# A change to a kernel

A Trainium2 kernel in Tile for eight cores. Each change is traced through the code before it is run; then its result is given, and at the end why.

## The inputs

From the reference program:

~~~python
D_MODEL = 1024
BATCH = 1
SEQ = 1024
DEPTH = 1
N_BRANCHES = 4
MIX_W = D_MODEL // 4
N_GROUPS = 4
GROUP_W = MIX_W // N_GROUPS
POOL_WINDOWS = (2, 4, 8, 16)
SHORT_CONV_K = 3
CONFORMER_CONV_K = 31
CHUNK = 128
COL_POOL = 0
COL_SCONV = MIX_W
COL_CONF = 4 * MIX_W
COL_GMLP = 6 * MIX_W
COL_GATE = 8 * MIX_W
IN_COLS = COL_GATE + N_BRANCHES * D_MODEL
MEM_LEN = 256
N_XA_HEADS = 4
XA_HEAD_DIM = D_MODEL // N_XA_HEADS
N_EXPERTS = 16
N_EXPERT_GROUPS = 4
EXPERTS_PER_GROUP = N_EXPERTS // N_EXPERT_GROUPS
GROUP_SCORE_TOPK = 2
TOP_K = 2
D_EXPERT = D_MODEL // 4
ALPHA = (2 * DEPTH) ** 0.25
BETA = (8 * DEPTH) ** -0.25
LN_EPS = 1e-5
kernel_name = 'hybrid_gated_pool_conv_gmlp_xattn_grouped_moe'
~~~

The reference program's inputs, by name, type and shape, before any split over the cores:

~~~text
x: bfloat16 [1, 1024, 1024]
mem: bfloat16 [1, 256, 1024]
w_in: bfloat16 [1, 1024, 6144]
b_gate: bfloat16 [1, 4096]
pool_w: bfloat16 [1, 4, 64, 64]
pool_scale: bfloat16 [1, 256]
sc_conv_w: bfloat16 [1, 3, 256]
cf_conv_w: bfloat16 [1, 31, 256]
cf_ln_g: bfloat16 [1, 256]
cf_ln_b: bfloat16 [1, 256]
gm_ln_g: bfloat16 [1, 256]
gm_ln_b: bfloat16 [1, 256]
gm_ws: bfloat16 [1, 4, 128, 128]
gm_bs: bfloat16 [1, 4, 128]
w_branch: bfloat16 [1, 4, 256, 1024]
w_out: bfloat16 [1, 1024, 1024]
ln1_g: bfloat16 [1, 1024]
ln1_b: bfloat16 [1, 1024]
xa_wq: bfloat16 [1, 1024, 1024]
xa_wkv: bfloat16 [1, 1024, 2048]
xa_wo: bfloat16 [1, 1024, 1024]
ln2_g: bfloat16 [1, 1024]
ln2_b: bfloat16 [1, 1024]
router_w: bfloat16 [1024, 16]
router_b: bfloat16 [16]
moe_w_gu: bfloat16 [1, 16, 1024, 512]
moe_w_down: bfloat16 [1, 16, 256, 1024]
ln3_g: bfloat16 [1, 1024]
ln3_b: bfloat16 [1, 1024]
~~~

## The kernel

This version passes the check below.

~~~python
import numpy as np
from contextlib import ExitStack
import concourse.bass as bass
from concourse import mybir
from concourse.libnrt import PhysicalAddress, get_dma_mask_from_physical, logical_to_physical_core_id
from concourse.kernels.custom_comms.operand import DstId, remote_transfer
from concourse.replica_groups import get_hbm_peer
F32 = mybir.dt.float32
I32 = mybir.dt.int32
BF16 = mybir.dt.bfloat16
ACT = mybir.ActivationFunctionType
ALU = mybir.AluOpType
AX = mybir.AxisListType
POOL = mybir.EngineType.Pool
FB = [mybir.EngineType.PE, mybir.EngineType.DVE, mybir.EngineType.Activation, mybir.EngineType.SP]
NCORES = 8
TOK = 128
D = 1024
HALO = 32
TH = TOK + HALO
TP = TH + TOK
NE = 16
CAP = 48
EPS = 1e-5
ALPHA = 2.0 ** 0.25
A2 = 2.0 * ALPHA
GROUPS = [list(range(8))]
def input_shard_spec():
    return {}
def _tables():
    import ml_dtypes
    per = np.ones((8, 128, 35), np.float32)
    for h in range(2):
        for p in range(128):
            win = (2, 4, 8, 16)[h * 2 + p // 64]
            per[:, p, h * 17 + 16] = 1.0 / win
            for t in range(16):
                per[0, p, h * 17 + t] = win / min(t + 1, win)
    per[0, :, 34] = 0.0
    tri = np.zeros((128, 128), np.float32)
    for t in range(128):
        tri[:t, t] = 1.0
        tri[t, t] = -128.0
    iota = np.tile(np.arange(CAP, dtype=np.float32) - 128.0, (128, 1))
    low = np.tile((np.triu(np.ones((4, 4), np.float32)) * 2.0 ** -126).reshape(1, 16), (128, 1))
    ident = np.eye(128, dtype=np.float32)
    hi = np.float32(ml_dtypes.bfloat16(A2))
    lo = np.float32(A2) - hi
    cst = np.concatenate([ident, ident * hi, ident * lo, tri, iota, low], axis=1).astype(ml_dtypes.bfloat16)
    return per, cst
def _phys(lg, slot):
    return logical_to_physical_core_id(lg, slot, trn_type="TRN2")
def kernel(tc, ins, outs):
    nc = tc.nc
    out = outs[0]
    V = nc.vector
    per_np, cst_np = _tables()
    per_d = nc.inline_tensor(per_np, name="per_tab")
    cst_d = nc.inline_tensor(cst_np, name="cst_tab")
    x = ins["x"][0]
    w_in = ins["w_in"][0].rearrange("(k p) n -> p k n", p=128)
    def wview(ap):
        return ap.rearrange("(k p) n -> p k n", p=128)
    def after(dma, dep):
        tc.add_manual_dep(dma.ins, dep.ins.name,
                          mybir.DependencyInfo(mybir.DependencyClass.Sync, mybir.DependencyReason.DATA),
                          reason="load order")
    def pair_send(cc, sem, dst, src):
        for arm in tc.SwitchCoreId([POOL], n=128):
            peer = get_hbm_peer(arm.pa)
            cc.remote_dma_fused([remote_transfer(dst_ids=[DstId(rid=peer.peer_routing_id, pnc=peer.peer_pid)],
                                                 dma_engine_mask=peer.peer_dma_mask, remote_sem=sem.sem, src=src, dst=dst)])
        cc.wait_inc(sem, 16, acquire=[dst])
    pid = nc.sync.partition_id()
    half = nc.sync.snap(pid % 2)
    prow = nc.sync.snap((pid + 7) % 8)
    peer = nc.sync.snap((pid + 1 + (pid % 2) * 6) % 8)
    with (
        tc.sbuf_pool(name="const", bufs=1) as cp,
        tc.sbuf_pool(name="wts", bufs=1) as wp,
        tc.sbuf_pool(name="act", bufs=1) as ap,
        tc.sbuf_pool(name="small", bufs=3) as sp,
        tc.psum_pool(name="ps", bufs=4) as ps,
        tc.psum_pool(name="psb", bufs=4) as psb,
        ExitStack() as ctx,
    ):
        def pst(shape, dt=F32):
            return ps.tile(shape, dt, tag="ps", name="ps")
        def pe_warm(n):
            p_ = pst([128, 512])
            for _ in range(n):
                nc.tensor.matmul(p_[:], lhsT=ident, rhs=cst[:, 0:512], start=True, stop=True)
        def pbk(n=512):
            return psb.tile([128, n], F32, tag="pb", name="pb")
        early = ExitStack()
        ep = early.enter_context(tc.sbuf_pool(name="early", bufs=1))
        es = early.enter_context(tc.sbuf_pool(name="esm", bufs=2))
        xo = ap.tile([128, D], BF16, name="xo")
        xh = ep.tile([HALO, D], BF16, name="xh")
        xp = ep.tile([128, D], BF16, name="xp")
        per = cp.tile([128, 35], F32, name="per")
        cst = cp.tile([128, 528 + CAP], BF16, name="cst")
        vr1 = cp.tile([68, 128], BF16, name="vr1")
        bgr = cp.tile([16, 128], BF16, name="bgr")
        vr2 = cp.tile([10, 128], BF16, name="vr2")
        vr3 = cp.tile([32, 128], BF16, name="vr3")
        ident, idhi, idlo, tri, iota = (cst[:, 0:128], cst[:, 128:256], cst[:, 256:384], cst[:, 384:512],
                                        cst[:, 512:512 + CAP])
        low = cst[:, 512 + CAP:528 + CAP]
        ws_in = cp.tile([128, 4, 128], BF16, name="ws_in")
        pw_in = cp.tile([128, 2, 64], BF16, name="pw_in")
        gmrow = cp.tile([1, 512], BF16, name="gmrow")
        memt = ep.tile([128, 2, D], BF16, name="memt")
        wk = ep.tile([128, 8, 128], BF16, name="wk")
        wv = ep.tile([128, 8, 128], BF16, name="wv")
        kvw = wview(ins["xa_wkv"][0])
        wout = wp.tile([128, 8, D], BF16, name="wout", tag="wout")
        wq = wp.tile([128, 8, D], BF16, name="wq", tag="wq")
        kv = ap.tile([128, 8, 512], BF16, name="kv")
        brP = ap.tile([128, 4, 2, 128], BF16, name="brP")
        mgR = ap.tile([128, 4, 128], BF16, name="mgR")
        l1b = cp.tile([128, 2, D], BF16, name="l1b")
        wbr = ep.tile([128, 4, 2, 512], BF16, name="wbr")
        def v128(ap_):
            return ap_.rearrange("(r c) -> r c", c=128)
        def load_in(c0, parts=1):
            t = ep.tile([128, 8, 512], BF16, name="w%d" % c0, tag="w%d" % c0)
            n = 8 // parts
            for q in range(parts):
                nc.sync.dma_start(out=t[:, q * n:q * n + n, :], in_=w_in[:, q * n:q * n + n, c0:c0 + 512])
            return t
        def load_gate(b, dep=None):
            t = ep.tile([128, 8, 512], BF16, name="wg%d" % b, tag=("wg0", "wg1", "w1024", "w1536")[b])
            d = nc.sync.dma_start(out=t[:], in_=w_in[:, :, bass.ds(half * 512 + (2048 + b * 1024), 512)])
            if dep is not None:
                after(d, dep)
            return t
        vpos = {"cf": 0, "sc": 62, "bg": 68, "cf_ln_g": 0, "cf_ln_b": 2, "pool_scale": 4, "gm_bs": 6,
                "ln1_g": 10, "ln1_b": 18, "ln2_g": 26, "ln2_b": 34}
        def vcol(nm, i):
            return vc2[:, vpos[nm] + i:vpos[nm] + i + 1]
        def scw(i):
            return vc1[:, 62 + i:63 + i]
        def rstd_of(mv, eps):
            ve = sp.tile([128, 1], F32, tag="ve", name="ve")
            V.tensor_scalar(ve[:], mv[:, 1:2], eps, None, ALU.add)
            rs = sp.tile([128, 1], F32, tag="rs", name="rs")
            nc.gpsimd.tensor_tensor(rs[:], ve[:], mhalf[:], ALU.pow)
            return rs
        cca = ctx.enter_context(ExitStack())
        ordered = ctx.enter_context(ExitStack())
        ordered.enter_context(tc.manual_schedule(engines={mybir.EngineType.PE, mybir.EngineType.DVE,
                                                          mybir.EngineType.Activation, mybir.EngineType.SP}))
        nc.scalar.dma_start(out=cst[:], in_=cst_d[:, :])
        nc.scalar.dma_start(out=vr1[0:62, :], in_=ins["cf_conv_w"][0].rearrange("k (h c) -> (k h) c", c=128))
        nc.scalar.dma_start(out=vr1[62:68, :], in_=ins["sc_conv_w"][0].rearrange("k (h c) -> (k h) c", c=128))
        nc.sync.dma_start(out=xh[:], in_=x[bass.ds(prow * TOK + (TOK - HALO), HALO), :])
        nc.sync.dma_start(out=xo[:], in_=x[bass.ds(pid * TOK, TOK), :])
        nc.sync.dma_start(out=per[:], in_=per_d[bass.ds(pid, 1), :, :].rearrange("a p t -> (a p) t"))
        w_cf = load_in(1024, 2)
        nc.sync.dma_start(out=bgr[:],
                          in_=ins["b_gate"][0].rearrange("(b h r c) -> h b r c", b=4, h=2, c=128)[bass.ds(half, 1)]
                          .rearrange("a b r c -> (a b) r c"))
        w_gm = load_in(1536)
        w_s2 = load_in(512)
        w_s1 = load_in(0)
        nc.sync.dma_start(out=xp[:], in_=x[bass.ds(peer * TOK, TOK), :])
        wgt = [load_gate(0)]
        nc.sync.dma_start(out=memt[:], in_=ins["mem"][0].rearrange("(a p) d -> p a d", p=128))
        for nm, n in (("cf_ln_g", 2), ("cf_ln_b", 2), ("pool_scale", 2)):
            nc.gpsimd.dma_start(out=vr2[vpos[nm]:vpos[nm] + n, :], in_=v128(ins[nm][0]))
        nc.gpsimd.dma_start(out=vr2[6:10, :], in_=ins["gm_bs"][0])
        nc.gpsimd.dma_start(out=ws_in[:], in_=ins["gm_ws"][0].rearrange("g t s -> t g s"))
        nc.gpsimd.dma_start(out=pw_in[:], in_=ins["pool_w"][0].rearrange("(h q) c d -> (q c) h d", q=2))
        nc.gpsimd.dma_start(out=gmrow[:, 0:256], in_=ins["gm_ln_g"][:, :])
        nc.gpsimd.dma_start(out=gmrow[:, 256:512], in_=ins["gm_ln_b"][:, :])
        ones1 = cp.tile([1, 128], BF16, name="ones1")
        V.memset(ones1[:], 1.0)
        mhalf = cp.tile([128, 1], F32, name="mhalf")
        V.memset(mhalf[:], -0.5)
        bd = cp.tile([128, 2, 128], BF16, name="bd")
        V.memset(bd[:], 0.0)
        warm = cp.tile([1, 1], F32, name="warm")
        nc.scalar.activation(warm[:], mhalf[0:1, :], ACT.Gelu_apprx_tanh)
        vps = pst([128, 68], BF16)
        nc.tensor.transpose(vps[:], vr1[0:68, :], ident[:68, :68])
        cfb = cp.tile([128, 62], BF16, name="cfb")
        nc.scalar.copy(cfb[:], vps[:, 0:62])
        vc1 = cp.tile([128, 68], F32, name="vc1")
        V.tensor_copy(vc1[:], vps[:])
        xT = ap.tile([128, 8, TP], BF16, name="xT")
        V.tensor_scalar(xh[:], xh[:], per[:HALO, 34:35], None, ALU.mult)
        for k in range(0, 8, 4):
            p1 = pst([128, 4, TH], BF16)
            for j in range(4):
                nc.tensor.transpose(p1[:, j, HALO:TH], xo[:, bass.ts(k + j, 128)], ident)
            for j in range(4):
                nc.tensor.transpose(p1[:, j, 0:HALO], xh[:, bass.ts(k + j, 128)], ident[:HALO, :HALO])
            if k:
                nc.scalar.copy(xT[:, k:k + 4, 0:TH], p1[:])
            else:
                V.tensor_copy(xT[:, k:k + 4, 0:TH], p1[:])
        diag = ep.tile([128, 62, 128], BF16, name="diag")
        nc.gpsimd.tensor_tensor(diag[:, 36:62, :], ident.rearrange("p (o c) -> p o c", o=1).to_broadcast([128, 26, 128]),
                                cfb[:, 36:62].rearrange("p (k o) -> p k o", o=1).to_broadcast([128, 26, 128]), ALU.mult)
        for k in range(24):
            V.tensor_scalar(diag[:, k, :], ident, vc1[:, k:k + 1], None, ALU.mult)
        cc = cca.enter_context(tc.collective(replica_groups=GROUPS, shared_outs=[kv[:], brP[:], mgR[:]], sems=3))
        s_kv, s_br, s_mg = cc.sems
        last_mm = [None]
        def proj2(wt, c, n=TH):
            p_ = pst([128, 2, n])
            for h in range(2):
                for k in range(8):
                    last_mm[0] = nc.tensor.matmul(p_[:, h, :], lhsT=wt[:, k, c + h * 128:c + h * 128 + 128],
                                                  rhs=xT[:, k, TH - n:TH], start=k == 0, stop=k == 7)
            return p_
        pb = proj2(w_cf, 256)
        pa = proj2(w_cf, 0)
        th = ep.tile([128, 2, TH], F32, name="th")
        nc.scalar.activation(th[:], pb[:], ACT.Tanh, scale=0.5)
        z = ep.tile([128, 2, TH], BF16, name="z")
        V.scalar_tensor_tensor(z[:], th[:], 1.0, pa[:], ALU.add, ALU.mult)
        for k in range(24, 36):
            V.tensor_scalar(diag[:, k, :], ident, vc1[:, k:k + 1], None, ALU.mult)
        puv = pst([128, 512])
        for k in range(8):
            nc.tensor.matmul(puv[:], lhsT=xT[:, k, HALO:TH], rhs=w_gm[:, k, :], start=k == 0, stop=k == 7)
        uv = ep.tile([128, 512], F32, name="uv")
        nc.scalar.activation(uv[:], puv[:], ACT.Gelu_apprx_tanh)
        st2 = sp.tile([128, 6], F32, tag="st", name="st")
        mv2 = sp.tile([128, 2], F32, tag="mv", name="mv")
        V.bn_stats(st2[:], uv[:, 256:512])
        V.bn_aggr(mv2[:], st2[:])
        rs2 = rstd_of(mv2, EPS)
        pcv = pst([128, 256])
        for h in range(2):
            for k in range(31):
                nc.tensor.matmul(pcv[:, h * 128:(h + 1) * 128], lhsT=z[:, h, 2 + k:2 + k + 128],
                                 rhs=diag[:, k * 2 + h, :], start=k == 0, stop=k == 30)
        pcg = proj2(w_s2, 256)
        got_s2 = last_mm[0]
        after(nc.sync.dma_start(out=wk[:], in_=kvw[:, :, bass.ds(pid * 128, 128)]), got_s2)
        after(nc.sync.dma_start(out=wv[:], in_=kvw[:, :, bass.ds(pid * 128 + 1024, 128)]), got_s2)
        wgt.append(load_gate(1, got_s2))
        for nm in ("ln1_g", "ln1_b", "ln2_g", "ln2_b"):
            o = vpos[nm] - 10
            after(nc.sync.dma_start(out=vr3[o:o + 8, :], in_=v128(ins[nm][0])), got_s2)
        cg = ep.tile([128, 2, TH], F32, name="cg")
        nc.scalar.copy(cg[:], pcg[:])
        pgb = pst([128, 512])
        nc.tensor.matmul(pgb[:], lhsT=ones1[:], rhs=gmrow[:], start=True, stop=True)
        gmb = ep.tile([128, 512], F32, name="gmb")
        nc.scalar.copy(gmb[:], pgb[:])
        wsm = ep.tile([128, 4, 128], BF16, name="wsm")
        wsT = ep.tile([128, 4, 128], BF16, name="wsT")
        nc.gpsimd.affine_select(wsm[:], ws_in[:], pattern=[[0, 4], [-1, 128]], compare_op=ALU.is_ge, fill=0.0,
                                base=0, channel_multiplier=1)
        pw = pst([128, 4, 128], BF16)
        for g in range(4):
            nc.tensor.transpose(pw[:, g, :], wsm[:, g, :], ident)
        nc.scalar.copy(wsT[:], pw[:])
        vps2 = pst([128, 10], BF16)
        nc.tensor.transpose(vps2[:], vr2[:], ident[:10, :10])
        vc2 = cp.tile([128, 42], F32, name="vc2")
        V.tensor_copy(vc2[:, 0:10], vps2[:])
        halfv = cp.tile([128, 4], F32, name="halfv")
        V.tensor_scalar(halfv[:], vc2[:, 0:4], 0.5, None, ALU.mult)
        vps3 = pst([128, 16], BF16)
        nc.tensor.transpose(vps3[:], bgr[:], ident[:16, :16])
        hbg = cp.tile([128, 16], F32, name="hbg")
        V.tensor_scalar(hbg[:], vps3[:], 0.5, None, ALU.mult)
        vn = ep.tile([128, 256], F32, name="vn")
        vb = ep.tile([128, 256], BF16, name="vb")
        V.tensor_scalar(vn[:], uv[:, 256:512], mv2[:, 0:1], rs2[:], ALU.subtract, ALU.mult)
        nc.gpsimd.tensor_tensor(vn[:], vn[:], gmb[:, 0:256], ALU.mult)
        nc.gpsimd.tensor_tensor(vb[:], vn[:], gmb[:, 256:512], ALU.add)
        pp_ = pst([128, 8, 128], BF16)
        for k in range(8):
            nc.tensor.transpose(pp_[:, k, :], xp[:, bass.ts(k, 128)], ident)
        nc.scalar.copy(xT[:, :, TH:TP], pp_[:])
        brT = ep.tile([128, 4, 2, 128], BF16, name="brT")
        st = sp.tile([128, 6], F32, tag="st", name="st")
        mv = sp.tile([128, 2], F32, tag="mv", name="mv")
        V.bn_stats(st[:], pcv[:])
        V.bn_aggr(mv[:], st[:])
        rs = rstd_of(mv, 4.0 * EPS)
        cn = ep.tile([128, 256], BF16, name="cn")
        V.tensor_scalar(cn[:], pcv[:], mv[:, 0:1], rs[:], ALU.subtract, ALU.mult)
        pbg = proj2(w_s2, 0, 128)
        bg = ep.tile([128, 2, 128], F32, name="bg")
        nc.scalar.copy(bg[:], pbg[:])
        psv = pst([128, 256])
        for g in range(4):
            nc.tensor.matmul(psv[:, g * 64:(g + 1) * 64], lhsT=wsT[:, g, :], rhs=vb[:, g * 64:(g + 1) * 64],
                             start=True, stop=True)
        dt_ = ep.tile([128, 256], BF16, name="dt_")
        for g in range(4):
            s_ = slice(g * 64, (g + 1) * 64)
            V.scalar_tensor_tensor(dt_[:, s_], psv[:, s_], vcol("gm_bs", g), uv[:, s_], ALU.add, ALU.mult)
        pct = pst([128, 2, 128], BF16)
        for h in range(2):
            nc.tensor.transpose(pct[:, h, :], cn[:, h * 128:(h + 1) * 128], ident)
        for h in range(2):
            yh = es.tile([128, 128], F32, tag="yh", name="yh")
            tn = es.tile([128, 128], F32, tag="tn", name="tn")
            nc.scalar.activation(tn[:], pct[:, h, :], ACT.Tanh, scale=halfv[:, h:h + 1], bias=halfv[:, 2 + h:3 + h])
            V.tensor_scalar(yh[:], pct[:, h, :], halfv[:, h:h + 1], halfv[:, 2 + h:3 + h], ALU.mult, ALU.add)
            V.scalar_tensor_tensor(brT[:, 2, h, :], tn[:], 1.0, yh[:], ALU.add, ALU.mult)
        pxs = proj2(w_s1, 256)
        pz = proj2(w_s1, 0)
        wgt.append(load_gate(2, last_mm[0]))
        pdt = pst([128, 2, 128], BF16)
        for h in range(2):
            nc.tensor.transpose(pdt[:, h, :], dt_[:, h * 128:(h + 1) * 128], ident)
        cx = ep.tile([128, 2, TH], F32, name="cx")
        V.tensor_tensor(cx[:], cg[:], pxs[:], ALU.mult)
        zp = ep.tile([128, 2, TH], F32, name="zp")
        nc.scalar.copy(zp[:], pz[:])
        nc.scalar.copy(brT[:, 3, :, :], pdt[:])
        for g in range(4):
            o = (g % 2) * 64
            nc.scalar.copy(bd[o:o + 64, g // 2, o:o + 64], pw_in[o:o + 64, g // 2, :])
        acc = ep.tile([128, 2, 128], F32, name="acc")
        for h in range(2):
            V.tensor_scalar(acc[:, h], cx[:, h, 30:158], scw(0 + h), None, ALU.mult)
            V.scalar_tensor_tensor(acc[:, h], cx[:, h, 31:159], scw(2 + h), acc[:, h], ALU.mult, ALU.add)
            V.scalar_tensor_tensor(acc[:, h], cx[:, h, 32:160], scw(4 + h), acc[:, h], ALU.mult, ALU.add)
        nc.gpsimd.tensor_tensor(brT[:, 1], acc[:], bg[:], ALU.mult)
        s2 = ep.tile([128, 2, TH], F32, name="s2")
        s4 = ep.tile([128, 2, TH], F32, name="s4")
        s8 = ep.tile([128, TH], F32, name="s8")
        S = ep.tile([128, 2, 128], F32, name="S")
        pl = ep.tile([128, 2, 128], BF16, name="pl")
        V.tensor_tensor(s2[:, :, 1:TH], zp[:, :, 1:TH], zp[:, :, 0:TH - 1], ALU.add)
        nc.scalar.copy(S[0:64, 0, :], s2[0:64, 0, 32:160])
        V.tensor_tensor(s4[:, :, 3:TH], s2[:, :, 3:TH], s2[:, :, 1:TH - 2], ALU.add)
        nc.scalar.copy(S[64:128, 0, :], s4[64:128, 0, 32:160])
        V.tensor_tensor(s8[:, 7:TH], s4[:, 1, 7:TH], s4[:, 1, 3:TH - 4], ALU.add)
        nc.scalar.copy(S[0:64, 1, :], s8[0:64, 32:160])
        V.tensor_tensor(S[64:128, 1, :], s8[64:128, 32:160], s8[64:128, 24:152], ALU.add)
        perv = per[:, 0:34].rearrange("p (h t) -> p h t", h=2)
        V.tensor_tensor(S[:, :, 0:16], S[:, :, 0:16], perv[:, :, 0:16], ALU.mult)
        pa_ = pst([128, 2, 128])
        for h in range(2):
            V.scalar_tensor_tensor(pl[:, h], S[:, h], per[:, h * 17 + 16:h * 17 + 17], zp[:, h, 32:160], ALU.mult, ALU.subtract)
        gts = []
        def gate(b, mid=None):
            wg = wgt[b]
            gt = ep.tile([128, 4, 256], F32, name="gt%d" % b)
            gts.append(gt)
            for jj in range(0, 4, 2):
                pg = pst([128, 2, 256])
                for j in range(2):
                    c = (jj + j) * 128
                    for k in range(8):
                        mm = nc.tensor.matmul(pg[:, j, :], lhsT=wg[:, k, c:c + 128], rhs=xT[:, k, HALO:TP],
                                              start=k == 0, stop=k == 7)
                for j in range(2):
                    i = b * 4 + jj + j
                    nc.scalar.activation(gt[:, jj + j, :], pg[:, j, :], ACT.Tanh, scale=0.5, bias=hbg[:, i:i + 1])
                if mid is not None and jj == 0:
                    mid()
            return mm
        macc = [ep.tile([128, 4, 128], F32, name="macc%d" % s) for s in range(2)]
        mgO = ap.tile([128, 4, 128], BF16, name="mgO")
        mgP = ap.tile([128, 4, 128], BF16, name="mgP")
        def term(b, s, j0=0, nj=4):
            br, mg = ((brT, mgO), (brP, mgP))[s]
            js = slice(j0, j0 + nj)
            pt = pst([128, nj, 128])
            for j in range(nj):
                c = (j0 + j) * 128
                for k in range(2):
                    nc.tensor.matmul(pt[:, j, :], lhsT=wbr[:, b, k, c:c + 128], rhs=br[:, b, k, :], start=k == 0, stop=k == 1)
            gsl = gts[b][:, js, s * 128:(s + 1) * 128]
            if b == 0:
                V.scalar_tensor_tensor(macc[s][:, js], gsl, 1.0, pt[:], ALU.add, ALU.mult)
            else:
                tm = es.tile([128, 4, 128], F32, tag="tm", name="tm")
                V.scalar_tensor_tensor(tm[:, 0:nj], gsl, 1.0, pt[:], ALU.add, ALU.mult)
                if b < 3:
                    nc.gpsimd.tensor_tensor(macc[s][:, js], macc[s][:, js], tm[:, 0:nj], ALU.add)
                else:
                    V.tensor_tensor(mg[:, js], macc[s][:, js], tm[:, 0:nj], ALU.add)
        g0 = gate(0)
        memT = ep.tile([128, 8, 256], BF16, name="memT")
        for a in range(2):
            for k in range(0, 8, 4):
                pm = pst([128, 4, 128], BF16)
                for j in range(4):
                    nc.tensor.transpose(pm[:, j, :], memt[:, a, bass.ts(k + j, 128)], ident)
                V.tensor_copy(memT[:, k:k + 4, a * 128:(a + 1) * 128], pm[:])
        for h in range(2):
            nc.tensor.matmul(pa_[:, h, :], lhsT=bd[:, h, :], rhs=pl[:, h, :], start=True, stop=True)
        for h in range(2):
            nc.scalar.activation(brT[:, 0, h, :], pa_[:, h, :], ACT.Identity, scale=vcol("pool_scale", h))
        pair_send(cc, s_br, brP[:], brT[:])
        for b in range(4):
            after(nc.sync.dma_start(out=wbr[:, b], in_=ins["w_branch"][0][b].rearrange("(k p) n -> p k n", p=128)[:, :, bass.ds(half * 512, 512)]), g0)
        wgt.append(load_gate(3, g0))
        kvs = ep.tile([128, 512], BF16, name="kvs")
        pk = pst([128, 256])
        for k in range(8):
            nc.tensor.matmul(pk[:], lhsT=wk[:, k, :], rhs=memT[:, k, :], start=k == 0, stop=k == 7)
        V.tensor_copy(kvs[:, 0:256], pk[:])
        pv = pst([128, 2, 128])
        for a in range(2):
            for k in range(8):
                nc.tensor.matmul(pv[:, a, :], lhsT=memT[:, k, a * 128:(a + 1) * 128], rhs=wv[:, k, :], start=k == 0, stop=k == 7)
        V.tensor_copy(kvs[:, 256:512], pv[:].rearrange("p a c -> p (a c)"))
        cc.remote_dma_broadcast_einops(kv[:], kvs[:], remote_sem=s_kv, repeat="R p f -> S p R f")
        cc.wait_inc(s_kv, 16, acquire=[kv[:]])
        vps4 = pst([128, 32], BF16)
        nc.tensor.transpose(vps4[:], vr3[:], ident[:32, :32])
        V.tensor_copy(vc2[:, 10:42], vps4[:])
        wov = ins["w_out"][0].rearrange("(k p) n -> p k n", p=128)
        wqv, wov2 = wview(ins["xa_wq"][0]), wview(ins["xa_wo"][0])
        g1 = gate(1)
        after(nc.sync.dma_start(out=wout[:, 0:4, :], in_=wov[:, bass.ds(half * 4, 4), :]), g1)
        after(nc.sync.dma_start(out=wout[:, 4:8, :], in_=wov[:, bass.ds(((pid + 1) % 2) * 4, 4), :]), g1)
        term(0, 0)
        g2 = gate(2)
        after(nc.sync.dma_start(out=wq[:, :, 0:512], in_=wqv[:, :, 0:512]), g2)
        term(0, 1)
        term(1, 0)
        term(1, 1)
        def mid3():
            term(2, 1)
            term(2, 0)
            term(3, 1, 0, 2)
            term(3, 0, 0, 2)
        gate(3, mid3)
        warm2 = cp.tile([1, 1], F32, name="warm2")
        nc.scalar.activation(warm2[:], gts[3][0:1, 3, 0:1], ACT.Exp, scale=0.0)
        term(3, 1, 2, 2)
        term(3, 0, 2, 2)
        pair_send(cc, s_mg, mgR[:], mgP[:])
        cca.close()
        pb1 = [pbk(), pbk()]
        for n in range(2):
            sl = slice(n * 512, (n + 1) * 512)
            nc.tensor.matmul(pb1[n][:], lhsT=idhi, rhs=xo[:, sl], start=True, stop=False)
            nc.tensor.matmul(pb1[n][:], lhsT=idlo, rhs=xo[:, sl], start=False, stop=False)
        for k0 in (0, 2):
            for n in range(2):
                sl = slice(n * 512, (n + 1) * 512)
                for k in range(k0, k0 + 2):
                    own_mg = nc.tensor.matmul(pb1[n][:], lhsT=mgO[:, k, :], rhs=wout[:, k, sl], start=False, stop=False)
        after(nc.sync.dma_start(out=wq[:, :, 512:1024], in_=wqv[:, :, 512:1024]), own_mg)
        for n in range(2):
            sl = slice(n * 512, (n + 1) * 512)
            for k in range(4):
                nc.tensor.matmul(pb1[n][:], lhsT=mgR[:, k, :], rhs=wout[:, 4 + k, sl], start=False, stop=k == 3)
        pe_warm(8)
        early.close()
        lp = ctx.enter_context(tc.sbuf_pool(name="late", bufs=1, reuse_waits="tile"))
        wo = lp.tile([128, 8, D], BF16, name="wo", tag="wo")
        wgu = lp.tile([128, 2, 8, 512], BF16, name="wgu")
        wdn = lp.tile([128, 2, 2, D], BF16, name="wdn")
        rw = lp.tile([128, 8, NE], BF16, name="rw")
        rb = lp.tile([1, NE], BF16, name="rb")
        l2b = lp.tile([128, 2, D], BF16, name="l2b")
        l3b = lp.tile([128, 2, D], BF16, name="l3b")
        gu_d = ins["moe_w_gu"][0]
        dn_d = ins["moe_w_down"][0]
        for i, nm in enumerate(("ln1_g", "ln1_b")):
            nc.sync.dma_start(out=l1b[:, i, :], in_=ins[nm][0].partition_broadcast(128))
        nc.sync.dma_start(out=wo[:], in_=wov2)
        nc.sync.dma_start(out=rw[:], in_=wview(ins["router_w"]))
        nc.sync.dma_start(out=rb[:], in_=ins["router_b"].rearrange("(a n) -> a n", a=1))
        for i, nm in enumerate(("ln2_g", "ln2_b")):
            nc.sync.dma_start(out=l2b[:, i, :], in_=ins[nm][0].partition_broadcast(128))
        for e in range(2):
            nc.sync.dma_start(out=wgu[:, e], in_=gu_d[bass.ds(pid * 2 + e, 1), :, :].rearrange("e (k p) n -> p (e k) n", p=128))
        nc.sync.dma_start(out=wdn[:], in_=dn_d[bass.ds(pid * 2, 2), :, :].rearrange("e (k p) n -> p e k n", p=128))
        for i, nm in enumerate(("ln3_g", "ln3_b")):
            nc.sync.dma_start(out=l3b[:, i, :], in_=ins[nm][0].partition_broadcast(128))
        def ln_stats(pb_, eps):
            st = sp.tile([128, 2, 6], F32, tag="lst", name="lst")
            for n in range(2):
                V.bn_stats(st[:, n, :], pb_[n][:])
            mv = sp.tile([128, 2], F32, tag="mv", name="mv")
            V.bn_aggr(mv[:], st[:].rearrange("p a b -> p (a b)"))
            rs = rstd_of(mv, eps)
            nb = sp.tile([128, 1], F32, tag="nb", name="nb")
            V.scalar_tensor_tensor(nb[:], mv[:, 0:1], -1.0, rs[:], ALU.mult, ALU.mult)
            return mv, rs, nb
        def norm_act(o, pb_, n, ln):
            sl = slice(n * 512, (n + 1) * 512)
            nc.scalar.activation(o[:, sl], pb_[n][:], ACT.Identity, scale=ln[1][:], bias=ln[2][:])
        def norm_quarters(o, pb_, ln):
            for j in range(2):
                sl = slice(j * 256, (j + 1) * 256)
                V.tensor_scalar(o[:, 512 + j * 256:768 + j * 256], pb_[1][:, sl], ln[0][:, 0:1], ln[1][:], ALU.subtract, ALU.mult)
                nc.scalar.activation(o[:, sl], pb_[0][:, sl], ACT.Identity, scale=ln[1][:], bias=ln[2][:])
        KORD = (4, 5, 0, 1, 6, 7, 2, 3)
        ln1 = ln_stats(pb1, 4.0 * EPS)
        x1n = lp.tile([128, D], BF16, name="x1n")
        norm_quarters(x1n, pb1, ln1)
        x1T = lp.tile([128, 8, 128], BF16, name="x1T")
        for q in range(4):
            p_ = pst([128, 2, 128], BF16)
            for j in range(2):
                nc.tensor.transpose(p_[:, j, :], x1n[:, bass.ts(KORD[2 * q + j], 128)], ident)
            for j in range(2):
                k = KORD[2 * q + j]
                if k < 3:
                    nc.scalar.activation(x1T[:, k, :], p_[:, j, :], ACT.Identity, scale=vcol("ln1_g", k), bias=vcol("ln1_b", k))
                else:
                    V.tensor_scalar(x1T[:, k, :], p_[:, j, :], vcol("ln1_g", k), vcol("ln1_b", k), ALU.mult, ALU.add)
        x1f = lp.tile([128, D], F32, name="x1f")
        x1hi = lp.tile([128, D], BF16, name="x1hi")
        x1lo = lp.tile([128, D], BF16, name="x1lo")
        for n in range(2):
            norm_act(x1f, pb1, n, ln1)
        for n in range(2):
            sl = slice(n * 512, (n + 1) * 512)
            nc.gpsimd.tensor_tensor(x1f[:, sl], x1f[:, sl], l1b[:, 0, sl], ALU.mult)
        for n in range(2):
            sl = slice(n * 512, (n + 1) * 512)
            nc.gpsimd.tensor_copy(x1hi[:, sl], x1f[:, sl])
            nc.gpsimd.tensor_tensor(x1lo[:, sl], x1f[:, sl], x1hi[:, sl], ALU.subtract)
        onec = lp.tile([128, 1], BF16, name="onec")
        nc.gpsimd.memset(onec[:], 1.0)
        onesf = lp.tile([1, 128], F32, name="onesf")
        nc.gpsimd.memset(onesf[:], 1.0)
        rwf = lp.tile([128, 8, NE], F32, name="rwf")
        nc.gpsimd.tensor_copy(rwf[:], rw[:])
        rwg = lp.tile([128, 8, NE], F32, name="rwg")
        o = vpos["ln2_g"]
        nc.gpsimd.tensor_tensor(rwg[:], rwf[:], vc2[:, o:o + 8].rearrange("p (k o) -> p k o", o=1).to_broadcast([128, 8, NE]), ALU.mult)
        rwh = lp.tile([128, 8, NE], BF16, name="rwh")
        rwl = lp.tile([128, 8, NE], BF16, name="rwl")
        nc.gpsimd.tensor_copy(rwh[:], rwg[:])
        nc.gpsimd.tensor_tensor(rwl[:], rwg[:], rwh[:], ALU.subtract)
        qT = lp.tile([128, 8, 128], BF16, name="qT")
        psc = {}
        nmx = sp.tile([128, 4], F32, tag="nmx", name="nmx")
        ssum = sp.tile([128, 4], F32, tag="ssum", name="ssum")
        rsum = sp.tile([128, 4], F32, tag="rsum", name="rsum")
        ex = lp.tile([128, 4, 256], BF16, name="ex")
        PT = lp.tile([128, 8, 128], BF16, name="PT")
        oT = lp.tile([128, 8, 128], BF16, name="oT")
        KQ = (4, 5, 0, 6, 1, 7, 2, 3)
        def q_(h):
            pq = pst([128, 2, 128])
            for j in range(2):
                c = (2 * h + j) * 128
                for k in KQ:
                    nc.tensor.matmul(pq[:, j, :], lhsT=wq[:, k, c:c + 128], rhs=x1T[:, k, :], start=k == KQ[0], stop=k == KQ[-1])
            V.tensor_scalar(qT[:, 2 * h:2 * h + 2, :], pq[:], 1.0 / 16.0, None, ALU.mult)
        def s_(h):
            hs = slice(h, h + 1)
            psc[h] = pbk(256)
            for j in range(2):
                nc.tensor.matmul(psc[h][:], lhsT=qT[:, 2 * h + j, :], rhs=kv[:, 2 * h + j, 0:256], start=j == 0, stop=j == 1)
            V.tensor_reduce(nmx[:, hs], psc[h][:], AX.X, ALU.max, negate=True)
            nc.scalar.activation(ex[:, h, :], psc[h][:], ACT.Exp, bias=nmx[:, hs], accum_out=ssum[:, hs])
        def sm_(h):
            hs = slice(h, h + 1)
            V.reciprocal(rsum[:, hs], ssum[:, hs])
            V.tensor_scalar(ex[:, h, :], ex[:, h, :], rsum[:, hs], 1.0 / ALPHA, ALU.mult, ALU.mult)
        def t_(h):
            pp = pst([128, 2, 128], BF16)
            for a in range(2):
                nc.tensor.transpose(pp[:, a, :], ex[:, h, a * 128:(a + 1) * 128], ident)
            nc.scalar.copy(PT[:, 2 * h:2 * h + 2, :], pp[:])
        def o_(h):
            po = pst([128, 2, 128])
            for j in range(2):
                for a in range(2):
                    nc.tensor.matmul(po[:, j, :], lhsT=kv[:, 2 * h + j, 256 + a * 128:384 + a * 128],
                                     rhs=PT[:, 2 * h + a, :], start=a == 0, stop=a == 1)
            V.tensor_copy(oT[:, 2 * h:2 * h + 2, :], po[:])
        pb2 = []
        def resid(n):
            sl = slice(n * 512, (n + 1) * 512)
            pb2.append(pbk())
            nc.tensor.matmul(pb2[n][:], lhsT=ones1[:], rhs=l1b[0:1, 1, sl], start=True, stop=False)
            nc.tensor.matmul(pb2[n][:], lhsT=ident, rhs=x1hi[:, sl], start=False, stop=False)
            nc.tensor.matmul(pb2[n][:], lhsT=ident, rhs=x1lo[:, sl], start=False, stop=False)
        q_(0)
        q_(1)
        s_(0)
        q_(2)
        s_(1)
        sm_(0)
        q_(3)
        s_(2)
        sm_(1)
        pe_warm(1)
        t_(0)
        s_(3)
        sm_(2)
        pe_warm(2)
        t_(1)
        o_(0)
        t_(2)
        o_(1)
        sm_(3)
        resid(0)
        t_(3)
        warm4 = cp.tile([1, 1], F32, name="warm4")
        nc.scalar.activation(warm4[:], ssum[0:1, 3:4], ACT.Sigmoid)
        o_(2)
        resid(1)
        prb = pst([1, NE])
        for k in range(8):
            nc.tensor.matmul(prb[:], lhsT=vcol("ln2_b", k), rhs=rwf[:, k, :], start=k == 0, stop=k == 7)
        crow = lp.tile([1, NE], F32, name="crow")
        V.tensor_tensor(crow[:], prb[:], rb[:], ALU.add)
        o_(3)
        for n in range(2):
            sl = slice(n * 512, (n + 1) * 512)
            for k in range(8):
                nc.tensor.matmul(pb2[n][:], lhsT=oT[:, k, :], rhs=wo[:, k, sl], start=False, stop=k == 7)
        pe_warm(8)
        identf = lp.tile([128, 128], F32, name="identf")
        nc.gpsimd.tensor_copy(identf[:], ident)
        ln2 = ln_stats(pb2, EPS / (ALPHA * ALPHA))
        x2f = lp.tile([128, D], F32, name="x2f")
        norm_quarters(x2f, pb2, ln2)
        x2n = lp.tile([128, D], BF16, name="x2n")
        for n in range(2):
            nc.gpsimd.tensor_copy(x2n[:, n * 512:(n + 1) * 512], x2f[:, n * 512:(n + 1) * 512])
        xhi = lp.tile([128, 8, 128], BF16, name="xhi")
        xlo = lp.tile([128, 8, 128], BF16, name="xlo")
        plg = pst([128, NE])
        nc.tensor.matmul(plg[:], lhsT=onesf[:], rhs=crow[:], start=True, stop=False)
        pT = [(pst([128, 256]) if q < 2 else pbk(256))[:].rearrange("p (k t) -> p k t", k=2) for q in range(4)]
        for i, k in enumerate(KORD):
            nc.tensor.transpose(pT[i // 2][:, i % 2, :], x2f[:, bass.ts(k, 128)], identf[:])
        for q in range(4):
            nc.scalar.copy(xhi[:, 2 * q:2 * q + 2, :], pT[q])
            V.tensor_tensor(xlo[:, 2 * q:2 * q + 2, :], pT[q], xhi[:, 2 * q:2 * q + 2, :], ALU.subtract)
        for i, k in enumerate(KORD):
            for r_ in (rwh, rwl):
                nc.tensor.matmul(plg[:], lhsT=xhi[:, i, :], rhs=r_[:, k, :], start=False, stop=False)
        for i, k in enumerate(KORD):
            nc.tensor.matmul(plg[:], lhsT=xlo[:, i, :], rhs=rwh[:, k, :], start=False, stop=i == 7)
        pe_warm(8)
        sc = lp.tile([128, 4, 4], F32, name="sc")
        nc.scalar.activation(sc[:].rearrange("p g e -> p (g e)"), plg[:], ACT.Sigmoid)
        warm3 = cp.tile([1, 1], F32, name="warm3")
        nc.scalar.activation(warm3[:], sc[0:1, 0, 0:1], ACT.Silu)
        def rank(v, g, name):
            d_ = lp.tile([128, g, 4, 4], F32, name="d" + name)
            t_ = lp.tile([128, g, 4, 4], F32, name="t" + name)
            r_ = lp.tile([128, g, 4], F32, name="r" + name)
            V.tensor_tensor(d_[:], v.rearrange("p g (o j) -> p g o j", o=1).to_broadcast([128, g, 4, 4]),
                            v.rearrange("p g (i o) -> p g i o", o=1).to_broadcast([128, g, 4, 4]), ALU.subtract)
            lw = low.rearrange("p (o i j) -> p o i j", o=1, i=4).to_broadcast([128, g, 4, 4])
            V.tensor_tensor(t_[:], d_[:], lw, ALU.is_ge)
            V.tensor_reduce(r_[:], t_[:], AX.X, ALU.add)
            return r_
        rk = rank(sc[:], 4, "e")
        top = lp.tile([128, 4, 4], F32, name="top")
        nc.gpsimd.tensor_scalar(top[:], rk[:], 1.5, None, ALU.is_lt)
        vals = lp.tile([128, 4, 4], F32, name="vals")
        V.scalar_tensor_tensor(vals[:], rk[:], 1.5, sc[:], ALU.is_lt, ALU.mult)
        gs = lp.tile([128, 1, 4], F32, name="gs")
        V.tensor_reduce(gs[:, 0, :], vals[:], AX.X, ALU.add)
        gr = rank(gs[:], 1, "g")
        first = gr[:, 0, :].rearrange("p (g o) -> p g o", o=1).to_broadcast([128, 4, 4])
        sel = lp.tile([128, NE], BF16, name="sel")
        V.scalar_tensor_tensor(sel[:].rearrange("p (g e) -> p g e", g=4), first, 0.5, top[:], ALU.is_lt, ALU.mult)
        ppos = pbk(NE)
        nc.tensor.matmul(ppos[:], lhsT=tri, rhs=sel[:], start=True, stop=True)
        pcnt = pbk(NE)
        nc.tensor.matmul(pcnt[0:1, :], lhsT=onec[:], rhs=sel[:], start=True, stop=True)
        S1 = [lp.tile([128, 8, CAP], BF16, name="S1%d" % e) for e in range(2)]
        pposv = ppos[:].rearrange("p (c e o) -> p e c o", e=2, o=1)
        def slots(e):
            V.tensor_tensor(S1[e][:], iota.rearrange("p (o j) -> p o j", o=1).to_broadcast([128, 8, CAP]),
                            pposv[:, e].to_broadcast([128, 8, CAP]), ALU.is_equal)
        xs = [lp.tile([128, 2, 8, 4, CAP], BF16, name="xs%d" % e) for e in range(2)]
        xr = [lp.tile([128, 2, 8, 4, CAP], BF16, name="xr%d" % e) for e in range(2)]
        yr = lp.tile([128, 8192], BF16, name="yr", tag="wo")
        yrv = [yr[:, 0:4096].rearrange("p (r c) -> p r c", r=8), yr[:, 4096:6144].rearrange("p (r c) -> p r c", r=8),
               yr[:, 6144:8192].rearrange("p (r c) -> p r c", r=8)]
        allo = wp.tile([128, 4, 7, 256], BF16, name="allo", tag="wq")
        ccb = ctx.enter_context(ExitStack())
        cc = ccb.enter_context(tc.collective(replica_groups=GROUPS, sems=11,
                                             shared_outs=[xr[0][:], xr[1][:], yr[:], allo[:]]))
        s_x, s_y, s_o = cc.sems[0:4], cc.sems[4:7], cc.sems[7:11]
        def dispatch(e, k, pool):
            kh, k4 = k // 4, k % 4
            p_ = pool()
            pv_ = p_[:, 0:8 * CAP].rearrange("p (s c) -> p s c", s=8)
            nc.tensor.matmul(pv_, lhsT=x2n[:, bass.ts(k, 128)], rhs=S1[e][:], start=True, stop=True)
            if k % 2:
                nc.scalar.activation(xs[e][:, kh, :, k4, :], pv_, ACT.Identity, scale=vcol("ln2_g", k), bias=vcol("ln2_b", k))
            else:
                V.tensor_scalar(xs[e][:, kh, :, k4, :], pv_, vcol("ln2_g", k), vcol("ln2_b", k), ALU.mult, ALU.add)
            if k4 == 3:
                sem = s_x[e * 2 + kh]
                cc.remote_dma_broadcast_einops(xr[e][:, kh].rearrange("p r k c -> p r (k c)"),
                                               xs[e][:, kh].rearrange("p s k c -> p s (k c)"),
                                               remote_sem=sem, rearrange="R p S f -> S p R f")
                cc.wait_inc(sem, 16, acquire=[xr[e][:, kh]])
        def full():
            return pst([128, 512])
        pf = []
        cols = [slice(h * 512 + q * 256, h * 512 + q * 256 + 256) for q in range(2) for h in range(2)]
        def pf_init():
            pf.extend([[pbk(256) for _ in range(2)] for _ in range(2)])
            for q in range(2):
                for h in range(2):
                    nc.tensor.matmul(pf[q][h][:], lhsT=ones1[:], rhs=l2b[0:1, 1, cols[q * 2 + h]], start=True, stop=False)
                    nc.tensor.matmul(pf[q][h][:], lhsT=ident, rhs=x2b[:, cols[q * 2 + h]], start=False, stop=False)
        x2b = lp.tile([128, D], BF16, name="x2b")
        cmax = lp.tile([1, 1], F32, name="cmax")
        flag = lp.tile([1, 1], I32, name="flag")
        for n in range(2):
            sl = slice(n * 512, (n + 1) * 512)
            nc.gpsimd.tensor_tensor(x2b[:, sl], x2f[:, sl], l2b[:, 0, sl], ALU.mult)
        cu = lp.tile([128, 4, 4], F32, name="cu")
        cuf = cu[:].rearrange("p g e -> p (g e)")
        csum = sp.tile([128, 1], F32, tag="cs", name="cs")
        comb = lp.tile([128, NE], F32, name="comb")
        V.scalar_tensor_tensor(cu[:], first, 0.5, vals[:], ALU.is_lt, ALU.mult)
        V.tensor_reduce(csum[:], cuf, AX.X, ALU.add)
        V.reciprocal(csum[:], csum[:])
        nc.gpsimd.tensor_scalar(comb[:], cuf, csum[:], 1.0 / ALPHA, ALU.mult, ALU.mult)
        ovw = lp.tile([128, NE], F32, name="ovw")
        slots(0)
        for k in range(4):
            dispatch(0, k, full)
        slots(1)
        V.tensor_reduce(cmax[:], pcnt[0:1, :], AX.X, ALU.max)
        V.scalar_tensor_tensor(ovw[:], ppos[:], float(CAP - 128), comb[:], ALU.is_ge, ALU.mult)
        for k in range(4, 8):
            dispatch(0, k, full)
        pf_init()
        for k in range(8):
            dispatch(1, k, full)
        combv = comb[:].rearrange("p (c e o) -> p e c o", e=2, o=1)
        G0 = lp.tile([128, 2, 8, 2, 64], BF16, name="G0")
        G = lp.tile([128, 2, 8, 128], BF16, name="G")
        nc.gpsimd.memset(G0[:], 0.0)
        for e in range(2):
            nc.gpsimd.tensor_tensor(G0[:, e, :, :, 0:CAP], S1[e][:].rearrange("p c (o j) -> p c o j", o=1).to_broadcast([128, 8, 2, CAP]),
                                    combv[:, e].rearrange("p c (o q) -> p c o q", o=1).to_broadcast([128, 8, 2, CAP]), ALU.mult)
        ysd = wp.tile([128, 8192], BF16, name="ysd", tag="wout")
        def g_transpose(e):
            for c in range(0, 8, 4):
                pgt = pst([128, 4, 128], BF16)
                for j in range(4):
                    nc.tensor.transpose(pgt[:, j, :], G0[:, e, c + j].rearrange("p h j -> p (h j)"), ident)
                nc.scalar.copy(G[:, e, c:c + 4, :], pgt[:])
        hT = lp.tile([128, 2, 2, 8, 64], BF16, name="hT")
        nc.gpsimd.memset(hT[:], 0.0)
        ysv = [ysd[:, 0:4096].rearrange("p (r c) -> p r c", r=8), ysd[:, 4096:6144].rearrange("p (r c) -> p r c", r=8),
               ysd[:, 6144:8192].rearrange("p (r c) -> p r c", r=8)]
        def y_send(i):
            cc.remote_dma_broadcast_einops(yrv[i], ysv[i], remote_sem=s_y[i], rearrange="R p S f -> S p R f")
            cc.wait_inc(s_y[i], 16, acquire=[yrv[i]])
        def combine(e, q, src, c0=0, c1=8):
            for c in range(c0, c1):
                for h in range(2):
                    hs = slice(h * 64, h * 64 + 64)
                    nc.tensor.matmul(pf[q][h][:], lhsT=G[hs, e, c, :], rhs=src[hs, c, :], start=False, stop=e == 1 and c == 7)
        for e in range(2):
            pgu = [pst([128, 8, CAP]) for _ in range(4)]
            for kh in range(2):
                for i in range(4):
                    c = (i % 2) * 256 + (i // 2) * 128
                    for k in range(4):
                        nc.tensor.matmul(pgu[i][:], lhsT=wgu[:, e, kh * 4 + k, c:c + 128], rhs=xr[e][:, kh, :, k, :],
                                         start=kh == 0 and k == 0, stop=kh == 1 and k == 3)
                    if kh and i % 2:
                        f = i // 2
                        sg = sp.tile([128, 8, CAP], F32, tag="sg", name="sg")
                        nc.scalar.activation(sg[:], pgu[i - 1][:], ACT.Silu)
                        V.tensor_tensor(hT[:, e, f, :, 0:CAP], sg[:], pgu[i][:], ALU.mult)
            g_transpose(e)
            if e == 0:
                V.tensor_scalar(flag[:], cmax[:], float(CAP), None, ALU.is_gt)
                for r_ in range(8):
                    p_ = pst([128, 512])
                    for f in range(2):
                        for h in range(2):
                            nc.tensor.matmul(p_[h * 64:h * 64 + 64, :], lhsT=hT[:, e, f, r_, :],
                                             rhs=wdn[:, e, f, h * 512:(h + 1) * 512], start=f == 0, stop=f == 1)
                    if r_ % 2:
                        V.tensor_copy(ysv[0][:, r_, :], p_[:])
                    else:
                        nc.scalar.copy(ysv[0][:, r_, :], p_[:])
                y_send(0)
            else:
                combine(0, 0, yrv[0][:, :, 0:256], 0, 4)
                for q in range(2):
                    for r_ in range(0, 8, 2):
                        p_ = pst([128, 2, 256])
                        for r2 in range(2):
                            for f in range(2):
                                for h in range(2):
                                    c = h * 512 + q * 256
                                    nc.tensor.matmul(p_[h * 64:h * 64 + 64, r2, :], lhsT=hT[:, e, f, r_ + r2, :],
                                                     rhs=wdn[:, e, f, c:c + 256], start=f == 0, stop=f == 1)
                        if r_ % 4:
                            V.tensor_copy(ysv[1 + q][:, r_:r_ + 2, :], p_[:])
                        else:
                            nc.scalar.copy(ysv[1 + q][:, r_:r_ + 2, :], p_[:])
                    y_send(1 + q)
                combine(0, 0, yrv[0][:, :, 0:256], 4, 8)
                combine(0, 1, yrv[0][:, :, 256:512])
        st = sp.tile([128, 4, 6], F32, tag="lst3", name="lst3", bufs=1)
        def stats(q):
            for h in range(2):
                V.bn_stats(st[:, q * 2 + h, :], pf[q][h][:])
        for q in range(2):
            if q:
                pe_warm(3)
            combine(1, q, yrv[1 + q])
            if q == 0:
                stats(0)
        over = nc.values_load(flag[0:1, 0:1], engines=FB, min_val=0, max_val=1)
        with tc.If(over > 0):
            x2T = x1hi[:].rearrange("p (k t) -> p k t", k=8)
            acc, hfT = x1f, x1lo[:, 0:256].rearrange("p (f t) -> p f t", f=2)
            sgf = sp.tile([128, 256], F32, tag="sgf", name="sgf", bufs=1)
            hf = sp.tile([128, 256], BF16, tag="hf", name="hf", bufs=1)
            wg_e = wgu[:, 0]
            wd_e = wdn[:, 0]
            V.memset(acc[:], 0.0)
            for k in range(8):
                p_ = pst([128, 128], BF16)
                nc.tensor.transpose(p_[:], x2n[:, bass.ts(k, 128)], ident)
                V.tensor_scalar(x2T[:, k, :], p_[:], vcol("ln2_g", k), vcol("ln2_b", k), ALU.mult, ALU.add)
            for e in range(NE):
                nc.sync.dma_start(out=wg_e, in_=wview(gu_d[e]))
                nc.sync.dma_start(out=wd_e, in_=wview(dn_d[e]))
                pg = pst([128, 512])
                for k in range(8):
                    nc.tensor.matmul(pg[:], lhsT=x2T[:, k, :], rhs=wg_e[:, k, :], start=k == 0, stop=k == 7)
                nc.scalar.activation(sgf[:], pg[:, 0:256], ACT.Silu)
                V.tensor_tensor(hf[:], sgf[:], pg[:, 256:512], ALU.mult)
                ph = pst([128, 2, 128], BF16)
                for f in range(2):
                    nc.tensor.transpose(ph[:, f, :], hf[:, bass.ts(f, 128)], ident)
                V.tensor_copy(hfT, ph[:])
                for n in range(2):
                    sl = slice(n * 512, (n + 1) * 512)
                    py = pst([128, 512])
                    for f in range(2):
                        nc.tensor.matmul(py[:], lhsT=hfT[:, f, :], rhs=wd_e[:, f, sl], start=f == 0, stop=f == 1)
                    V.scalar_tensor_tensor(acc[:, sl], py[:], ovw[:, e:e + 1], acc[:, sl], ALU.mult, ALU.add)
            for n in range(4):
                V.tensor_tensor(pf[n // 2][n % 2][:], pf[n // 2][n % 2][:], acc[:, cols[n]], ALU.add)
            stats(0)
        stats(1)
        mv = sp.tile([128, 2], F32, tag="mv", name="mv")
        V.bn_aggr(mv[:], st[:].rearrange("p a b -> p (a b)"))
        rs = rstd_of(mv, EPS / (ALPHA * ALPHA))
        x3g = lp.tile([128, D], F32, name="x3g")
        of = lp.tile([128, D], BF16, name="of")
        def shift(n):
            V.scalar_tensor_tensor(x3g[:, cols[n]], pf[n // 2][n % 2][:], mv[:, 0:1], l3b[:, 0, cols[n]], ALU.subtract, ALU.mult)
        def scale(n):
            V.scalar_tensor_tensor(of[:, cols[n]], x3g[:, cols[n]], rs[:], l3b[:, 1, cols[n]], ALU.mult, ALU.add)
        shift(0)
        shift(1)
        scale(0)
        scale(1)
        shift(2)
        scale(2)
        shift(3)
        scale(3)
        for arm in tc.SwitchCoreId([POOL], n=512):
            rank_ = arm.logical % 8
            slot = arm.node_id_4
            base = arm.logical - rank_
            if rank_:
                to = _phys(base, slot)
                pa = PhysicalAddress.from_phys(to)
                for n in range(4):
                    cc.remote_dma_fused([remote_transfer(
                        dst_ids=[DstId(rid=pa.rid, pnc=pa.pnc)],
                        dma_engine_mask=get_dma_mask_from_physical(arm.pa.phys, to), remote_sem=s_o[n].sem,
                        src=of[:, cols[n]], dst=allo[:, n, rank_ - 1, :])])
            else:
                m = sum(bin(get_dma_mask_from_physical(_phys(base + r_, slot), arm.pa.phys)).count("1")
                        for r_ in range(1, 8))
                for n in range(4):
                    cc.wait_inc(s_o[n], m, acquire=[allo[:, n]])
        with tc.If(pid == 0):
            def own(n):
                nc.sync.dma_start(out=out[0][0:128, cols[n]], in_=of[:, cols[n]])
            def other(n):
                nc.sync.dma_start(out=out[0][128:1024, cols[n]].rearrange("(r p) f -> p r f", p=128), in_=allo[:, n])
            own(0)
            own(1)
            other(0)
            own(2)
            own(3)
            for n in range(1, 4):
                other(n)
        ccb.close()
~~~

## The check

Each version is built for the chip and then run in the instruction-level simulator with its race detector on. The run must end, and the outputs must be finite and agree with the reference within bounds. A version can fail by a data race, a semaphore race, a deadlock, NaN or inf, wrong values, a read of memory that it has not written, or a refusal by the build. The simulator fills memory that was never written with NaN and refuses most reads of bytes that still belong to an earlier tile. Tile gives a tile its slot at its first write; tiles of one tag take their slots in the order in which the code first writes them, while other ready work may be reordered; a deadlock over slots is found when the kernel is built.

## Change 1, to the kernel above

~~~diff
--- before.py
+++ after.py
@@ -640,6 +640,7 @@
         for i, k in enumerate(KORD):
             nc.tensor.matmul(plg[:], lhsT=xlo[:, i, :], rhs=rwh[:, k, :], start=False, stop=i == 7)
         pe_warm(8)
+        x2b = lp.tile([128, D], BF16, name="x2b")
         sc = lp.tile([128, 4, 4], F32, name="sc")
         nc.scalar.activation(sc[:].rearrange("p g e -> p (g e)"), plg[:], ACT.Sigmoid)
         warm3 = cp.tile([1, 1], F32, name="warm3")
@@ -669,6 +670,14 @@
         nc.tensor.matmul(ppos[:], lhsT=tri, rhs=sel[:], start=True, stop=True)
         pcnt = pbk(NE)
         nc.tensor.matmul(pcnt[0:1, :], lhsT=onec[:], rhs=sel[:], start=True, stop=True)
+        pf = [None, None]
+        cols = [slice(h * 512 + q * 256, h * 512 + q * 256 + 256) for q in range(2) for h in range(2)]
+        def pf_init(q):
+            pf[q] = [pbk(256) for _ in range(2)]
+            for h in range(2):
+                nc.tensor.matmul(pf[q][h][:], lhsT=ones1[:], rhs=l2b[0:1, 1, cols[q * 2 + h]], start=True, stop=False)
+                nc.tensor.matmul(pf[q][h][:], lhsT=ident, rhs=x2b[:, cols[q * 2 + h]], start=False, stop=False)
+        pf_init(0)
         S1 = [lp.tile([128, 8, CAP], BF16, name="S1%d" % e) for e in range(2)]
         pposv = ppos[:].rearrange("p (c e o) -> p e c o", e=2, o=1)
         def slots(e):
@@ -701,15 +710,6 @@
                 cc.wait_inc(sem, 16, acquire=[xr[e][:, kh]])
         def full():
             return pst([128, 512])
-        pf = []
-        cols = [slice(h * 512 + q * 256, h * 512 + q * 256 + 256) for q in range(2) for h in range(2)]
-        def pf_init():
-            pf.extend([[pbk(256) for _ in range(2)] for _ in range(2)])
-            for q in range(2):
-                for h in range(2):
-                    nc.tensor.matmul(pf[q][h][:], lhsT=ones1[:], rhs=l2b[0:1, 1, cols[q * 2 + h]], start=True, stop=False)
-                    nc.tensor.matmul(pf[q][h][:], lhsT=ident, rhs=x2b[:, cols[q * 2 + h]], start=False, stop=False)
-        x2b = lp.tile([128, D], BF16, name="x2b")
         cmax = lp.tile([1, 1], F32, name="cmax")
         flag = lp.tile([1, 1], I32, name="flag")
         for n in range(2):
@@ -732,7 +732,7 @@
         V.scalar_tensor_tensor(ovw[:], ppos[:], float(CAP - 128), comb[:], ALU.is_ge, ALU.mult)
         for k in range(4, 8):
             dispatch(0, k, full)
-        pf_init()
+        pf_init(1)
         for k in range(8):
             dispatch(1, k, full)
         combv = comb[:].rearrange("p (c e o) -> p e c o", e=2, o=1)
~~~

### Trace

1. The diff, hunk by hunk.
   - Hunk 1 moves `x2b = lp.tile([128, D], BF16, name="x2b")` up, to just after `pe_warm(8)` and before `sc`. It touches pool `late` and the tile name only.
   - Hunk 2 puts `pf = [None, None]`, `cols`, `def pf_init(q)` and the call `pf_init(0)` after the `pcnt` matmul. Two tiles of tag `pb` and four matmuls move up; they read `ones1`, `l2b`, `ident` and `x2b`.
   - Hunk 3 removes the old `pf`, `cols`, `pf_init` and the old `x2b` tile line.
   - Hunk 4 turns `pf_init()` into `pf_init(1)`: the other two `pb` tiles and four matmuls, at the old place.

2. Space. `x2b` is one tile of 2048 bytes per partition in both versions. Only the line that creates it moves, so there is no growth to add up.

3. Slots of tag `pb`, with `psb` at `bufs=4`. Question: does taking two `pf` tiles early leave too few slots? In code order the first writes are `pb1` (slots 0, 1), `psc[0]` to `psc[3]` (2, 3, 0, 1), `pb2` (2, 3), `pT[2]` and `pT[3]` (0, 1), `ppos` (2), `pcnt` (3). Now `pf[0]` comes next and takes 0 and 1. Their earlier owners `pT[2]` and `pT[3]` have as last readers `nc.scalar.copy(xhi[...], pT[q])` and the `V.tensor_tensor(xlo...)`, both earlier in the code and needed by the `plg` matmuls. So these slots come free without waiting on anything later.

4. `pf[1]` then takes slots 2 and 3, from `ppos` and `pcnt`. The last reads of `ppos` are `slots(1)` and the `ovw` line; that of `pcnt` is `V.tensor_reduce(cmax[:], pcnt[0:1, :], ...)`. All three stand before `for k in range(4, 8)` and therefore before `pf_init(1)`. The dispatches use `full`, which draws from tag `ps`. No cycle over slots of tag `pb` is seen.

5. Indices and accumulation. `cols` is built by the same expression: `cols[0]` = 0:256 (q=0, h=0), `cols[1]` = 512:768, `cols[2]` = 256:512, `cols[3]` = 768:1024. `pf_init(0)` uses `cols[0]` and `cols[1]`; `pf_init(1)` uses `cols[2]` and `cols[3]`. `pf[q] = [...]` fills the list that `combine`, `stats` and `shift` index. Each `pf` tile has its own bank, so the `start=True` matmul of one does not clear the written-bits of another: the Trainium skill's PSUM page gives the zero region as one 2 KiB bank by the quadrants written. This closes.

6. Operands of the early matmuls. `ones1` is set by `V.memset` near the top. `ident` is a view of `cst`, loaded by a DMA at the top. `l2b` is loaded by two `nc.sync.dma_start` lines right after the `late` pool opens. Each has its writer ahead of `pf_init(0)` in the code, so Tile has a read-after-write edge to draw for each. The shapes are legal: lhsT [1,128] with rhs [1,256], lhsT [128,128] with rhs [128,256], output [128,256] F32, which is 1 KiB of one bank.

7. The remaining operand is `x2b`. Question: who writes it before `pf_init(0)`? The only writer printed is `nc.gpsimd.tensor_tensor(x2b[:, sl], x2f[:, sl], l2b[:, 0, sl], ALU.mult)`, in the loop `for n in range(2)` after the lines for `cmax` and `flag`. That loop is context in hunk 3 and does not move. Hunk 1 moves only the `lp.tile` line, which writes nothing.

8. The order by hand. In the new code:
   - `x2b = lp.tile(...)` makes a name without bytes;
   - `sc`, `rank`, `sel`, `ppos` and `pcnt` are traced;
   - `pf_init(0)`, h=0, traces a matmul with `rhs=x2b[:, 0:256]`;
   - h=1 traces one with `rhs=x2b[:, 512:768]`;
   - then come `S1`, `xs`, `xr`, `yr`, `allo`, the collective and `dispatch`'s definition;
   - only then are the two GpSimd writes of `x2b[:, 0:512]` and `x2b[:, 512:1024]` traced.

   The first traced access of `x2b` is a read.

9. Can the write still run first? Tile derives its edges from the history of accesses in the order of tracing. The read finds no earlier write, so no read-after-write edge exists. The later write finds the read and gets a write-after-read edge, which holds it behind the matmul. PE also lies under `tc.manual_schedule(engines={PE, DVE, Activation, SP})`, so its matmuls keep the code order. The GpSimd write is outside that set, yet the write-after-read edge holds it anyway. The order is therefore fixed the wrong way round on every schedule.

10. What the matmul would meet. A tile gets its slot at its first write, and here none has happened. The `late` pool opens after `early.close()`, so `x2b`'s bytes may be memory that was never written or memory an `early` tile used; which of the two, the printed lines do not settle. In the first case the content is NaN, in the second the read is refused as bytes of an earlier tile. Both are reads of memory the version has not written for this tile. Were such a read let through, NaN or stale values would enter `pf[0]` and so the output columns of `cols[0]` and `cols[1]`.

11. Could it show up as a deadlock instead? A scheduler that makes the read wait for a slot only the later write takes would close a cycle with the write-after-read edge. How the builder treats a read with no earlier write is not printed, so this stays a lesser possibility.

12. The other places. `pf_init(1)` reads `x2b[:, 256:512]` and `x2b[:, 768:1024]` after the writes in the code, so it is ordered by a true dependency. `cols` has no use between hunk 2 and its old place that could miss it. The semaphores and the collective's `sems=11` are untouched.

13. Weighing. Slots, banks, shapes and indices close. One fault is certain: `pf_init(0)` reads `x2b[:, cols[0]]` and `x2b[:, cols[1]]` ahead of the only lines that write `x2b`, on every schedule. NaN in the output would only follow from that read, and a build-time deadlock depends on unseen builder behaviour. The forecast is a failure by a read of memory not yet written.

Verdict before the run: it reads memory that it has not written, or goes out of bounds (chance of passing: 2 in 100).

### Result

The version read memory that it had not written, or went out of bounds.

~~~text
concourse.bass_interp.WorkerFailure: Worker process crashed during simulation: 1 (exit code 1), 2 (exit code 1), 3 (exit code 1), 4 (exit code 1), 5 (exit code 1), 6 (exit code 1), 7 (exit code 1), 8 (exit code 1)
Worker 1 raised RuntimeError: Attempt to read data for sbuf tensor x2b_1545 (id: 141) accessed memory that's potentially conflicting with
- wg1_388 (line 133, id: 48)
(The other workers' errors are in this exception's `raised`, and on stderr.)
~~~

## Trying a fix

Steps 7 to 10 found this fault: the refused read of x2b_1545 (id 141) is `rhs=x2b[...]` in `pf_init(0)`, and wg1_388 (id 48) is the `early` owner of those bytes. The loop that writes `x2b` must precede the call; beside its moved tile line keeps `pf_init(0)` early.

~~~diff
--- before.py
+++ after.py
@@ -642,4 +642,7 @@
         pe_warm(8)
         x2b = lp.tile([128, D], BF16, name="x2b")
+        for n in range(2):
+            sl = slice(n * 512, (n + 1) * 512)
+            nc.gpsimd.tensor_tensor(x2b[:, sl], x2f[:, sl], l2b[:, 0, sl], ALU.mult)
         sc = lp.tile([128, 4, 4], F32, name="sc")
         nc.scalar.activation(sc[:].rearrange("p g e -> p (g e)"), plg[:], ACT.Sigmoid)
@@ -713,7 +716,4 @@
         cmax = lp.tile([1, 1], F32, name="cmax")
         flag = lp.tile([1, 1], I32, name="flag")
-        for n in range(2):
-            sl = slice(n * 512, (n + 1) * 512)
-            nc.gpsimd.tensor_tensor(x2b[:, sl], x2f[:, sl], l2b[:, 0, sl], ALU.mult)
         cu = lp.tile([128, 4, 4], F32, name="cu")
         cuf = cu[:].rearrange("p g e -> p (g e)")
~~~

Both halves of `x2b` are now written ahead of `pf_init(0)`, so its matmuls get read-after-write edges, and the first write claims `x2b`'s slot, on bytes that `wg1` held. The sources `x2f` and `l2b` are written earlier in the code. No tile is added, and the `pb` slots still turn over as 0, 1 for `pf[0]` and 2, 3 for `pf[1]`. The remaining risk is an unseen slot wait behind the earlier `pf[0]`; it looks small. Chance of passing: 93 in 100.

The patched version passed the check.

The run confirms that the moved products give `pf_init(0)` its producer and that no slot cycle or race follows; the patched version was not run on a chip. The patch cures the fault and keeps the change whole: `pf_init(0)` stays after `pcnt`, `pf_init(1)` at the old place. The two products now stand before `top` in the code, though Pool is outside the manual schedule. No other printed place needs the same mend.

## Why change 1 failed

The deciding rule is the check's own: most reads of bytes that still belong to an earlier tile are refused, this matmul's read of `x2b` among them, and a tile takes its slot only at its first write. Before the change, the GpSimd products stood ahead of `pf_init()`, so each read had a producer. A chip would be harmed too: by the code, the matmuls would add whatever those bytes held into `pf[0]`, and that reaches `of` (not run).

The trace in hindsight. Steps 7 to 9 decided it, and they hold: the GpSimd write stayed behind, and the first traced access was a read. Step 10 left open whether the bytes would be unwritten or an `early` tile's; the message settles it as the second. Step 11's doubt about a deadlock is settled as well: the version was built and failed in simulation. The slot order of steps 3 and 4 recounts correctly, and the passing run of the patched version agrees with it.

To carry over. When a change moves a consumer earlier, with or without the tile's creation line, check that the instructions that write the bytes it reads still stand ahead of it; in Tile the `tile()` line supplies no bytes, and a read traced before the first write gets no producer.
